# A change to a kernel

A Trainium2 kernel in raw Bass. Each change is traced through the code before it is run; then its result is given, and at the end why.

## The inputs

From the reference program:

~~~python
D_MODEL = 2048
BATCH = 1
SEQ = 256
DEPTH = 1
CHUNK = 64
N_META = 16
MIX_WIDTH = D_MODEL
LRU_WIDTH = MIX_WIDTH // 2
LRU_BLOCKS = 8
LRU_BLOCK_W = LRU_WIDTH // LRU_BLOCKS
CONV_W = 4
LRU_C = 8.0
ATT_HEADS = 8
ATT_QK_DIM = (MIX_WIDTH - LRU_WIDTH) // (2 * ATT_HEADS)
ATT_V_DIM = 2 * ATT_QK_DIM
ATT_WIDTH = ATT_HEADS * ATT_V_DIM
QK_WIDTH = ATT_HEADS * 2 * ATT_QK_DIM
IN_PROJ_WIDTH = 2 * LRU_WIDTH + 2 * QK_WIDTH + ATT_WIDTH
Q_BLOCK = 128
N_GROUPS = 4
EXPERTS_PER_GROUP = 4
N_EXPERTS = N_GROUPS * EXPERTS_PER_GROUP
TOP_K_INNER = 2
D_EXPERT = 512
RMS_EPS = 1e-6
kernel_name = "hybrid_rglru_diffattn_hmoe_block"
_drawn_inputs = setup_inputs
def setup_inputs(seed: int = 0) -> dict:
    key = jax.random.key(seed)
    ks = jax.random.split(key, 28)
    f32 = jnp.float32
    def nrm(k, shape, scale):
        return jax.random.normal(k, shape, f32) * scale
    rad = jax.random.uniform(ks[10], (DEPTH, LRU_WIDTH), f32, 0.9, 0.999)
    s = rad ** (1.0 / LRU_C)
    lru_a_param = jnp.log(s) - jnp.log1p(-s)
    return {
        "x": nrm(ks[0], (BATCH, SEQ, D_MODEL), 1.0),
        "meta_tokens": nrm(ks[1], (N_META, D_MODEL), 1.0),
        "norm1_g": 1.0 + nrm(ks[2], (DEPTH, D_MODEL), 0.02),
        "w_in": nrm(ks[3], (DEPTH, D_MODEL, IN_PROJ_WIDTH), D_MODEL ** -0.5),
        "conv_w": nrm(ks[4], (DEPTH, CONV_W, LRU_WIDTH), CONV_W ** -0.5),
        "conv_b": nrm(ks[5], (DEPTH, LRU_WIDTH), 0.02),
        "gate_a_w": nrm(ks[6], (DEPTH, LRU_BLOCKS, LRU_BLOCK_W, LRU_BLOCK_W), LRU_BLOCK_W ** -0.5),
        "gate_a_b": nrm(ks[7], (DEPTH, LRU_WIDTH), 0.02),
        "gate_x_w": nrm(ks[8], (DEPTH, LRU_BLOCKS, LRU_BLOCK_W, LRU_BLOCK_W), LRU_BLOCK_W ** -0.5),
        "gate_x_b": nrm(ks[9], (DEPTH, LRU_WIDTH), 0.02),
        "lru_a_param": lru_a_param,
        "lambda_q1": nrm(ks[11], (DEPTH, ATT_QK_DIM), 0.1),
        "lambda_k1": nrm(ks[12], (DEPTH, ATT_QK_DIM), 0.1),
        "lambda_q2": nrm(ks[13], (DEPTH, ATT_QK_DIM), 0.1),
        "lambda_k2": nrm(ks[14], (DEPTH, ATT_QK_DIM), 0.1),
        "subln_g": 1.0 + nrm(ks[15], (DEPTH, ATT_V_DIM), 0.02),
        "w_out": nrm(ks[16], (DEPTH, MIX_WIDTH, D_MODEL), MIX_WIDTH ** -0.5),
        "norm2_g": 1.0 + nrm(ks[17], (DEPTH, D_MODEL), 0.02),
        "router_g_w": nrm(ks[18], (DEPTH, D_MODEL, N_GROUPS), D_MODEL ** -0.5),
        "router_g_b": nrm(ks[19], (DEPTH, N_GROUPS), 0.01),
        "router_e_w": nrm(ks[20], (DEPTH, D_MODEL, N_EXPERTS), D_MODEL ** -0.5),
        "router_e_b": nrm(ks[21], (DEPTH, N_EXPERTS), 0.01),
        "exp_w_gate": nrm(ks[22], (DEPTH, N_EXPERTS, D_MODEL, D_EXPERT), D_MODEL ** -0.5),
        "exp_w_up": nrm(ks[23], (DEPTH, N_EXPERTS, D_MODEL, D_EXPERT), D_MODEL ** -0.5),
        "exp_w_down": nrm(ks[24], (DEPTH, N_EXPERTS, D_EXPERT, D_MODEL), D_EXPERT ** -0.5),
        "final_norm_g": 1.0 + nrm(ks[25], (D_MODEL,), 0.02),
    }
def setup_inputs(seed=0):
    import zlib
    import numpy as np
    out = dict(_drawn_inputs(seed))
    spreads = {}
    factors = {'gate_a_b': 8.0,
     'gate_x_b': 8.0,
     'subln_g': 3.583,
     'norm2_g': 3.93,
     'router_g_b': 8.0,
     'router_e_b': 8.0,
     'final_norm_g': 2.721}
    for name, (base, spread) in spreads.items():
        noise = np.random.default_rng([zlib.crc32(name.encode()), seed]).standard_normal(out[name].shape)
        drawn = base * np.exp(spread * noise) if base else spread * noise
        out[name] = __import__('jax').numpy.asarray(drawn.astype(out[name].dtype))
    for name, factor in factors.items():
        out[name] = (out[name] * factor).astype(out[name].dtype)
    return out
~~~

## The kernel

This version passes the check below. Parts that the changes do not touch are left out, as marked.

~~~python
from contextlib import ExitStack
import concourse.bass as bass
from concourse import mybir
P = 128
D = 2048
KC = D // P
TX = 256
NM = 16
T = NM + TX
NT = TX // P
HEADS = 8
DH = 64
# ... lines 13 to 25 left out
PW = 2 * F
# ... lines 27 to 34 left out
N_QKV = 3 * HEADS
N_LRU = 2 * LB
N_OUT = D // P
LRU0 = N_QKV
OUT0 = N_QKV + N_LRU
N_CHUNKS = OUT0 + N_OUT
QKV_RING = 3
TURN_BANKS = 6
RING = 4
# ... lines 44 to 52 left out
def ds(start, size):
    return bass.ds(start, size)
class Steps:
    def __init__(self, eng, sem):
        self.eng, self.sem, self.base, self.k = eng, sem, 0, 0
# ... lines 58 to 67 left out
def looped(eng, steps, first, count, body, per_body, ticks=None):
# ... lines 69 to 78 left out
def build(nc, x, meta_tokens, norm1_g, w_in, conv_w, conv_b, gate_a_w, gate_a_b, gate_x_w, gate_x_b,
          lru_a_param, lambda_q1, lambda_k1, lambda_q2, lambda_k2, subln_g, w_out, norm2_g,
          router_g_w, router_g_b, router_e_w, router_e_b, exp_w_gate, exp_w_up, exp_w_down,
          final_norm_g, out):
    with ExitStack() as ctx:
        ctx.enter_context(nc.allow_non_contiguous_dma("small parameter loads"))
        def sem(name):
            return ctx.enter_context(nc.semaphore(name))
# ... lines 87 to 99 left out
            return nc.alloc_sbuf_tensor_at(name, shape, dt, offset=offset), offset, offset + n
        def region(start, end, *parts):
            o = start
            got = []
            for name, shape, dt in parts:
                t, _, o = place(name, shape, dt, o)
                got.append(t)
            assert o <= end, (parts[-1][0], o, end)
            return got
        h_res, _, _ = place("h_res", [P, NT, D], F32)
        mix_hi, MIX, _ = place("mix_hi", [P, KC, TX], F32R)
# ... lines 111 to 119 stand in the diff
        for s in range(RING):
            t, o, _ = place(f"raw{s}", [P, KC, P], F32)
            raw.append(t)
            w_lo.append(place(f"w_lo{s}", [P, KC, P], F32R, o)[0])
            w_hi.append(place(f"w_hi{s}", [P, KC, P], F32R)[0])
        STAGE_END = base[0]
        WREG = base[0]
        m_raw, m_lo, m_hi = [], [], []
        SLOT_BYTES = 4 * PW
        for n in range(SLOTS):
            here = None if n < SLOTS - 2 else STAGE + 2 * SLOT_BYTES * (n - (SLOTS - 2))
            t, o, _ = place(f"m_raw{n}", [P, PW], F32, here)
            m_raw.append(t)
            m_lo.append(place(f"m_lo{n}", [P, PW], F32R, o)[0])
            m_hi.append(place(f"m_hi{n}", [P, PW], F32R, None if here is None else here + SLOT_BYTES)[0])
        WREG_END = base[0]
        hn_lo, hn_hi, gu_sb, th, h_f, h_hl, sel, ident_r, rt, back, gates, tok = region(
            STAGE + 4 * SLOT_BYTES, STAGE_END, ("hn_lo", [P, NT, KC, P], F32R), ("hn_hi", [P, NT, KC, P], F32R),
            ("gu_sb", [P, 2, F], F32), ("th", [P, FC, C], F32), ("h_f", [P, FC, C], F32),
# ... lines 139 to 145 stand in the diff
            ("q_t", [P, TX], F32), ("k_t", [P, T], F32), ("v_t", [P, T], F32), ("v_tm", [P, NT, P], F32),
            ("v_meta", [NM, P], F32), ("s_sb", [P, 2, SW], F32), ("a_sb", [P, SW], F32),
            ("at_x", [P, NT, TX], F32), ("at_m", [NM, TX], F32), ("o_sb", [P, NT, P], F32),
            ("u_pad", [P, CONVW - 1 + T], F32), ("yg_t", [P, 2, TX], F32), ("xc", [P, T], F32),
            ("th_ri", [P, 2, T], F32), ("a_t", [P, T], F32), ("tg", [P, T], F32),
            ("lr1", [P, T], F32), ("lr2", [P, T], F32), ("lr3", [P, T], F32), ("gl1", [P, 2, TX], F32),
            ("gl2", [P, 2, TX], F32), ("hs_t", [P, 2, T], F32), ("g_w", [P, 2, 2, P], F32), ("lru_f", [P, TX], F32), ("junk_a", [P, NT, P], F32))
        yout, fgain = region(WREG, WREG_END, ("yout", [P, NT, D], F32), ("fgain", [P, D], F32))
        def small(name, shape, dt=F32):
            return place(name, shape, dt)[0]
        ident = small("ident", [P, P])
# ... lines 157 to 162 left out
        rw = small("rw", [P, KC, NG + NE])
# ... lines 164 to 172 left out
        stat = small("stat", [P, 96])
# ... lines 174 to 176 left out
        h_s = [small(f"h_s{i}", [P, NT, P]) for i in range(2)]
        h_tt = [small(f"h_t{i}", [P, TX]) for i in range(2)]
        sg = small("sg", [P, 1])
        ps = ctx.enter_context(nc.psum_tensor("ps", [P, 8, 512], F32))
# ... lines 181 to 184 left out
        wg_rows = exp_w_gate[0].rearrange("e (p c) f -> e p (c f)", c=KC)
        wu_rows = exp_w_up[0].rearrange("e (p c) f -> e p (c f)", c=KC)
# ... lines 187 to 191 left out
        raw_in = [sem(f"raw_in{i}") for i in range(RING)]
# ... lines 193 to 201 left out
        hi_ready, lo_ready, chunk_done, acc_out = sem("hi_ready"), sem("lo_ready"), sem("chunk_done"), sem("acc_out")
        v_turned, v_out = sem("v_turned"), sem("v_out")
        scores_done, biased = sem("scores_done"), sem("biased")
        max_ready, probs_ready, a_ready = sem("max_ready"), sem("probs_ready"), sem("a_ready")
        a_turned, a_out = sem("a_turned"), sem("a_out")
        o_done, o_sq, o_ms, o_rstd, o_out, o_turned = (sem("o_done"), sem("o_sq"), sem("o_ms"), sem("o_rstd"),
                                                       sem("o_out"), sem("o_turned"))
        mix_hi_ready, mix_lo_ready = sem("mix_hi_ready"), sem("mix_lo_ready")
        xc_ready, gates_done, th_ri_ready, ix_ready, at_ready = (
            sem("xc_ready"), sem("gates_done"), sem("th_ri_ready"), sem("ix_ready"), sem("at_ready"))
        q_ready, sqrt_ready, scanned, lru_ready = sem("q_ready"), sem("sqrt_ready"), sem("scanned"), sem("lru_ready")
        gelu_in, gelu_th, gelu_ready = sem("gelu_in"), sem("gelu_th"), sem("gelu_ready")
        o_back, h_ready, h_kept, h_turned, h_t_ready, logits_done = (
# ... lines 215 to 221 stand in the diff
        members, ranks_done, sel_ready, tab_ready = (
            sem("members"), sem("ranks_done"), sem("sel_ready"), sem("tab_ready"))
        m_hi_ready, m_lo_dve, m_lo_pool = sem("m_hi_ready"), sem("m_lo_dve"), sem("m_lo_pool")
        part_used, gathered, listed, x_rows_left, x_rows_right = (
            sem("part_used"), sem("gathered"), sem("listed"), sem("x_rows_left"), sem("x_rows_right"))
        x_turned, x_even, x_odd = sem("x_turned"), sem("x_even"), sem("x_odd")
        g_copied, u_copied, g_turned, u_turned, th_ready = (
            sem("g_copied"), sem("u_copied"), sem("g_turned"), sem("u_turned"), sem("th_ready"))
        gated = sem("gated")
        h_f_ready, h_hi_ready, h_ready_e = sem("h_f_ready"), sem("h_hi_ready"), sem("h_ready_e")
        tok_ready, back_ready = sem("tok_ready"), sem("back_ready")
# ... lines 233 to 235 left out
        def chunk_use(n_slot, phase, i):
            before = {"qkv": 0, "lru": HEADS, "out": HEADS + N_LRU // RING}[phase]
            if n_slot == RING - 1 and phase != "qkv":
# ... lines 239 to 249 left out
        HRS, YSQ, YRS = 36, 38, 40
# ... lines 251 to 253 left out
        def qkv_src(h, j):
            return w_in_rows[:, :, ds(2 * LW + j * 1024 + h * P, P)]
        def lru_src(g, j):
            return w_in_rows[:, :, ds(j * LW + g * P, P)]
        block = ctx.enter_context(nc.Block())
        @block.sync
        def _(sp_e):
            eng = sp_e
            eng.dma_start(metan[:, :], meta_tokens).then_inc(x_in[2], 16)
            eng.dma_start(h_res[:, 0, :], x_rows[:, 0, :]).then_inc(x_in[0], 16)
            eng.dma_start(h_res[:, 1, :], x_rows[:, 1, :]).then_inc(x_in[1], 16)
            def load_qkv(h, j, first=False):
                n = 3 * h + j
                if not is0(h):
                    eng.wait_ge(chunk_done, n - QKV_RING + 1)
                eng.dma_start(raw[j][:, :, :], qkv_src(h, j)).then_inc(raw_in[j], 16)
            for j in range(3):
                load_qkv(0, j)
                if j == 0:
                    for r, src in ((ROW_G1, norm1_g[0].rearrange("(c p) -> c p", p=P)),
                                   (ROW_G2, norm2_g[0].rearrange("(c p) -> c p", p=P)),
# ... lines 275 to 281 left out
            for k, lam in enumerate((lambda_q1, lambda_q2, lambda_k1, lambda_k2)):
                eng.dma_start(lam_in[:, k, :], lam.partition_broadcast(P)).then_inc(misc_in, 16)
            eng.dma_start(rw[:, :, 0:NG], router_g_w[0].rearrange("(c p) g -> p c g", p=P)).then_inc(misc_in, 16)
            eng.dma_start(rw[:, :, NG:], router_e_w[0].rearrange("(c p) g -> p c g", p=P)).then_inc(misc_in, 16)
            eng.dma_start(rb[:, 0:NG], router_g_b.partition_broadcast(P)).then_inc(misc_in, 16)
            eng.dma_start(rb[:, NG:], router_e_b.partition_broadcast(P)).then_inc(misc_in, 16)
# ... lines 288 to 290 left out
            def load_lru(i):
                for s in range(RING):
                    if is0(i):
                        if s < QKV_RING:
                            eng.wait_ge(chunk_done, LRU0 - QKV_RING + s + 1)
                    else:
                        eng.wait_ge(chunk_done, LRU0 + RING * i + s - RING + 1)
                    eng.dma_start(raw[s][:, :, :], lru_src(2 * i + s // 2, s % 2)).then_inc(raw_in[s], 16)
                    if s % 2 == 0:
# ... lines 300 to 302 left out
                        eng.dma_start(g_w[:, s // 2, 0, :], gate_a_w[0, ds(g, 1)].rearrange("g i j -> i (g j)"))\
                           .then_inc(gates_in[s // 2], 16)
                        eng.dma_start(g_w[:, s // 2, 1, :], gate_x_w[0, ds(g, 1)].rearrange("g i j -> i (g j)"))\
# ... lines 306 to 308 left out
                load_lru(i)
            def load_out(m, s):
                eng.wait_ge(chunk_done, OUT0 + m - RING + 1)
                eng.dma_start(raw[s][:, :, :], w_out_rows[:, :, ds(m * P, P)]).then_inc(raw_in[s], 16)
            def load_part(e, s):
                if s < 16:
                    rows = (wg_rows if s < 8 else wu_rows)[ds(e, 1), :, (s % 8) * PW:(s % 8 + 1) * PW]
                else:
                    rows = wd_rows[ds(e, 1), (s - 16) // 2, :, (s % 2) * PW:(s % 2 + 1) * PW]
                eng.dma_start(m_raw[s % SLOTS][:, :], rows.rearrange("e p n -> (e p) n")).then_inc(slot_in[s % SLOTS], 16)
            for s in range(RING):
# ... lines 320 to 339 stand in the diff
            def load_unit(k, e):
                for s in range(PARTS):
                    eng.wait_ge(part_used, PARTS * k + s - SLOTS + 1)
                    load_part(e, s)
            with eng.Fori(1, NE) as k:
                load_unit(k, k)
            eng.wait_ge(tab_ready, 1)
            units = eng.value_load(tab_i[0:1, N_TAB:N_TAB + 1], min_val=NE, max_val=NE + MORE)
            with eng.Fori(NE, NE + MORE) as k:
                with eng.If(units > k):
                    e = eng.value_load(tab_i[0:1, ds(k - NE, 1)], min_val=0, max_val=NE - 1)
# ... lines 351 to 353 left out
            eng.dma_start(fgain[:, :], final_norm_g.partition_broadcast(P)).then_inc(fgain_in, 16)
            for t in range(NT):
                for j in range(2):
                    eng.wait_ge(yout_ready, 2 * t + j + 1)
                    cs = slice(j * D // 2, (j + 1) * D // 2)
# ... lines 359 to 361 left out
        def _(eng):
# ... lines 363 to 419 left out
                step.done(eng.tensor_scalar(gl1[:, b, :], gl1[:, b, :], 0.044715, 1.0, ALU.mult, ALU.add))
                eng.tensor_tensor(gl1[:, b, :], gl1[:, b, :], yg, ALU.mult).then_inc(gelu_in, 1)
                eng.wait_ge(gelu_th, g + 1)
                apart(eng)
                step.done(eng.tensor_scalar(gl2[:, b, :], gl2[:, b, :], 1.0, 0.5, ALU.add, ALU.mult))
                eng.tensor_tensor(gl1[:, b, :], gl2[:, b, :], yg, ALU.mult).then_inc(gelu_ready, 1)
            def lru_pair(i):
                lru(i, 0)
                lru(i, 1)
            lru_pair(0)
# ... lines 430 to 446 stand in the diff
                eng.tensor_tensor(m_lo[n][:, :], m_raw[n][:, :], m_hi[n][:, :].bitcast(F32), ALU.subtract)\
                   .then_inc(m_lo_pool, 1)
            def unit(k):
                for s in POOL_PARTS:
                    m_low(k, s)
            unit(0)
            with eng.Fori(1, NE) as k:
                unit(k)
            eng.wait_ge(tab_ready, 1)
            units = eng.value_load(tab_i[0:1, N_TAB:N_TAB + 1], min_val=NE, max_val=NE + MORE)
# ... lines 457 to 464 left out
        def _(eng):
            step = Steps(eng, act_step)
            for t in range(NT):
                eng.wait_ge(x_in[t], 16)
                eng.activation(junk[:, :], h_res[:, t, :], ACT.Square, accum_out=stat[:, SQ + t:SQ + t + 1])\
                   .then_inc(sq_ready, 1)
                eng.wait_ge(sq_ready, t + 1)
            def hi(n, s, use):
                eng.wait_ge(raw_in[s], 16 * use)
                eng.activation(w_hi[s][:, :, :], raw[s][:, :, :], ACT.Copy).then_inc(hi_ready, 1)
            hi(0, 0, 1)
            eng.wait_ge(rstd_ready, 2)
            eng.activation(xn[:, 1, :], h_res[:, 1, :], ACT.Copy, scale=stat[:, RSTD + 1:RSTD + 2]).then_inc(xn1_ready, 1)
            eng.wait_ge(cols_ready, 1)
            for c in range(KC):
                eng.wait_ge(xt_turned, c + 1)
                eng.activation(xt_hi[:, c, :], ps[:, 1 + c % TURN_BANKS, 0:T], ACT.Copy,
                               scale=col[:, ROW_G1 + c:ROW_G1 + c + 1]).then_inc(xt_hi_ready, 1)
# ... lines 483 to 494 left out
            def mix_high(h):
                eng.wait_ge(o_turned, h + 1)
                eng.activation(mix_hi[:, ds(LB + h, 1), :].rearrange("p a t -> p (a t)"), ps[:, 6, 0:TX], ACT.Copy,
                               scale=sg[:, 0:1]).then_inc(mix_hi_ready, 1)
# ... lines 499 to 506 left out
            def qkv(h):
# ... lines 508 to 510 left out
                eng.wait_ge(chunk_done, n + 1)
                eng.activation(q_t[:, :], ps[:, 0, 0:TX], ACT.Copy).then_inc(acc_out, 1)
                if not is0(h):
                    o_squares(h - 1)
                eng.wait_ge(chunk_done, n + 2)
                eng.activation(k_t[:, :], ps[:, 1, 0:T], ACT.Copy).then_inc(acc_out, 1)
# ... lines 517 to 521 left out
                eng.wait_ge(chunk_done, n + 3)
                eng.activation(v_t[:, :], ps[:, 2, 0:T], ACT.Copy).then_inc(acc_out, 1)
# ... lines 524 to 526 left out
            def gelu_tanh(g, b):
                eng.wait_ge(gelu_in, g + 1)
                eng.activation(gl2[:, b, :], gl1[:, b, :], ACT.Tanh, scale=0.7978845608028654).then_inc(gelu_th, 1)
            def mix_lru(g):
                eng.wait_ge(lru_ready, g + 1)
                eng.activation(mix_hi[:, ds(g, 1), :].rearrange("p a t -> p (a t)"), lru_f[:, :], ACT.Copy)\
                   .then_inc(mix_hi_ready, 1)
            def lru(i, b):
# ... lines 535 to 547 left out
                eng.wait_ge(chunk_done, n + 1)
                at_least(eng, xc_ready, g)
                eng.activation(u_pad[:, CONVW - 1:], ps[:, 0, 0:T], ACT.Copy).then_inc(acc_out, 1)
# ... lines 551 to 555 left out
                for k in range(2):
                    eng.activation(th_ri[:, k, :], ps[:, 3 + k, 0:T], ACT.Tanh, bias=halfb[:, ds(k * LB + g, 1)],
                                   scale=0.5).then_inc(th_ri_ready, 1)
                eng.wait_ge(th_ri_ready, 2 * g + 1)
                at_least(eng, scanned, g)
                eng.activation(a_t[:, :], th_ri[:, 0, :], ACT.Exp, bias=sp[:, 6, ds(g, 1)], scale=sp[:, 6, ds(g, 1)])\
                   .then_inc(at_ready, 1)
                eng.activation(tg[:, :], th_ri[:, 0, :], ACT.Tanh, bias=sp[:, 7, ds(g, 1)], scale=sp[:, 7, ds(g, 1)])\
# ... lines 564 to 567 left out
                eng.activation(lr3[:, :], lr2[:, :], ACT.Sqrt, scale=0.25).then_inc(sqrt_ready, 1)
                if peeled and b == 0:
                    mix_high(HEADS - 1)
                eng.wait_ge(chunk_done, n + 2)
                at_least(eng, gelu_ready, g - 1)
                eng.activation(yg_t[:, b, :], ps[:, 1, 0:TX], ACT.Copy).then_inc(acc_out, 1)
# ... lines 574 to 580 left out
            def h_squares(m, b):
                eng.wait_ge(h_ready, m + 1)
                for t in range(NT):
                    eng.activation(ps[:, 7, (NT * b + t) * P:(NT * b + t + 1) * P], h_s[b][:, t, :], ACT.Square,
                                   accum_out=stat[:, ds(HSQ + t * N_OUT + m, 1)]).then_inc(h_sq, 1)
            def project(i, s, last=False):
                m = RING * i + s
                n = OUT0 + m
                eng.wait_ge(chunk_done, n + 1)
                at_least(eng, o_back, m - 1)
                eng.activation(o_t[s % 2][:, :], ps[:, s % 2, 0:TX], ACT.Copy).then_inc(acc_out, 1)
# ... lines 592 to 597 left out
            mix_lru(LB - 2)
            gelu_tanh(LB - 1, 1)
            hi(OUT0 + 2, 2, chunk_use(2, "out", 0))
            mix_lru(LB - 1)
            for s in range(RING):
                project(0, s)
            with eng.Fori(1, N_OUT // RING - 1) as i:
                for s in range(RING):
                    project(i, s)
            for s in range(RING):
                project(N_OUT // RING - 1, s, last=True)
# ... lines 609 to 616 stand in the diff
            eng.wait_ge(rt_max, 2)
            eng.activation(rt[:, 10, :, 1:2], rt[:, 10, :, 0:1], ACT.Exp).then_inc(rt_exp, 1)
            def m_high(k, *parts):
                for s in parts:
                    eng.wait_ge(slot_in[s % SLOTS], 16 * (PARTS // SLOTS * k + s // SLOTS + 1))
                    eng.activation(m_hi[s % SLOTS][:, :], m_raw[s % SLOTS][:, :], ACT.Copy).then_inc(m_hi_ready, 1)
            def y_high(k):
                eng.wait_ge(part_used, PARTS * k)
                for j in range(2):
                    eng.activation(y_hi[:, 2 * j:2 * j + 2, :], ps[:, 3 + 2 * j:5 + 2 * j, :], ACT.Copy)\
                       .then_inc(y_hi_ready, 1)
            def x_rows_out(k):
                eng.wait_ge(gathered, k + 1)
                at_least(eng, x_turned, 4 * k)
                eng.activation(x_s[:, 0:D // 2].rearrange("p (b n) -> p b n", b=2), ps[:, 3:5, :], ACT.Copy)\
                   .then_inc(x_rows_left, 1)
            def x_out(k, j):
                eng.wait_ge(x_turned, 4 * k + j + 1)
                eng.activation(x_hl[:, 4 * j:4 * j + 4, :, :].rearrange("p c h s -> p (c h s)"), ps[:, 7, :], ACT.Copy)\
                   .then_inc(x_even, 1)
            def unit(k):
                if not is0(k):
                    m_high(k, *range(0, 6))
                    y_high(k)
                    m_high(k, 6, 7)
                m_high(k, *range(8, 14))
                eng.wait_ge(part_used, PARTS * k + 8)
                eng.activation(gu_sb[:, 0, :], ps[:, 0, :], ACT.Copy).then_inc(g_copied, 1)
                m_high(k, *range(14, 18))
                eng.wait_ge(g_turned, k + 1)
                eng.activation(th[:, :, :].rearrange("p f c -> p (f c)"), ps[:, 2, 0:FC * C], ACT.Tanh, scale=0.5)\
                   .then_inc(th_ready, 1)
                x_rows_out(k + 1)
                m_high(k, *range(18, 21))
                eng.wait_ge(part_used, PARTS * k + 16)
                eng.activation(gu_sb[:, 1, :], ps[:, 1, :], ACT.Copy).then_inc(u_copied, 1)
                x_out(k + 1, 0)
                eng.wait_ge(h_f_ready, k + 1)
# ... lines 655 to 668 stand in the diff
            eng.wait_ge(tab_ready, 1)
            units = eng.value_load(tab_i[0:1, N_TAB:N_TAB + 1], min_val=NE, max_val=NE + MORE)
            with eng.Fori(NE, NE + MORE) as k:
                with eng.If(units > k):
                    unit(k)
            y_high(units)
            for t in range(NT):
                eng.wait_ge(added, 4 * units)
                apart(eng)
                eng.activation(yout[:, t, :], h_res[:, t, :], ACT.Square,
                               accum_out=stat[:, YSQ + t:YSQ + t + 1]).then_inc(y_sq, 1)
        @block.vector
        def _(eng):
# ... lines 682 to 685 left out
            step.done(eng.tensor_scalar(stat[0:NM, RSTD + 2:RSTD + 3], stat[0:NM, SQ + 2:SQ + 3], 1.0 / D, EPS,
                                        ALU.mult, ALU.add))
            eng.wait_ge(sq_ready, NT)
            eng.tensor_scalar(stat[:, RSTD:RSTD + 2], stat[:, SQ:SQ + 2], 1.0 / D, EPS, ALU.mult, ALU.add)\
# ... lines 690 to 695 left out
            eng.tensor_scalar(xn[:, 0, :], h_res[:, 0, :], stat[:, RSTD:RSTD + 1], None, ALU.mult).then_inc(xn_ready, 1)
            def lo(n, s):
                eng.wait_ge(hi_ready, n + 1)
                eng.tensor_tensor(w_lo[s][:, :, :], raw[s][:, :, :], w_hi[s][:, :, :].bitcast(F32), ALU.subtract)\
                   .then_inc(lo_ready, 1)
            lo(0, 0)
            for c in range(KC):
                eng.wait_ge(xt_hi_ready, c + 1)
                eng.wait_ge(cols_ready, 1)
                eng.scalar_tensor_tensor(out=xt_lo[:, c, :], in0=ps[:, 1 + c % TURN_BANKS, 0:T],
                                         scalar=col[:, ROW_G1 + c:ROW_G1 + c + 1],
                                         in1=xt_hi[:, c, :].bitcast(F32), op0=ALU.mult, op1=ALU.subtract)\
# ... lines 708 to 720 left out
            step.done(eng.tensor_tensor(stat[:, LAM:LAM + 1], stat[:, LP + 1:LP + 2], stat[:, LP:LP + 1], ALU.subtract))
# ... lines 722 to 746 left out
            def o_norm(h):
# ... lines 748 to 751 left out
                eng.tensor_tensor(o_sb[:, :, :], ps[:, 7, TX:2 * TX].rearrange("p (t d) -> p t d", t=NT),
                                  stat[:, ORS:ORS + NT].unsqueeze(2).to_broadcast([P, NT, P]), ALU.mult)\
                   .then_inc(o_out, 1)
            def softmax_in(h):
                step.done(eng.tensor_scalar(bias[:, :], bias[:, :], 0.5, None, ALU.mult))
                eng.wait_ge(scores_done, h + 1)
                eng.scalar_tensor_tensor(out=s_sb[:, :, :], in0=ps[:, 3:5, 0:SW], scalar=DH ** -0.5,
                                         in1=bias[:, :].unsqueeze(1).to_broadcast([P, 2, SW]), op0=ALU.mult,
# ... lines 760 to 777 left out
            def mix_low(h):
                eng.wait_ge(mix_hi_ready, h + 1)
                eng.scalar_tensor_tensor(out=mix_lo[:, ds(LB + h, 1), :].rearrange("p a t -> p (a t)"),
                                         in0=ps[:, 6, 0:TX], scalar=sg[:, 0:1],
                                         in1=mix_hi[:, ds(LB + h, 1), :].rearrange("p a t -> p (a t)").bitcast(F32),
                                         op0=ALU.mult, op1=ALU.subtract).then_inc(mix_lo_ready, 1)
# ... lines 784 to 798 left out
            def finish(g, b):
                eng.wait_ge(gelu_ready, g + 1)
                eng.wait_ge(mix_lo_ready, HEADS + g)
                eng.tensor_tensor(lru_f[:, :], hs_t[:, b, NM:T], gl1[:, b, :], ALU.mult).then_inc(lru_ready, 1)
            def mix_lru_low(g):
                eng.wait_ge(mix_hi_ready, HEADS + g + 1)
                eng.tensor_tensor(mix_lo[:, ds(g, 1), :].rearrange("p a t -> p (a t)"), lru_f[:, :],
                                  mix_hi[:, ds(g, 1), :].rearrange("p a t -> p (a t)").bitcast(F32),
                                  ALU.subtract).then_inc(mix_lo_ready, 1)
            def lru(i, b):
# ... lines 809 to 817 left out
                for k in range(CONVW):
                    src = u_pad[:, CONVW - 1 - k:CONVW - 1 - k + T]
                    tap = col[:, ds(ROW_CW + k * LB + g, 1)]
                    if k == 0:
                        step.done(eng.tensor_scalar(xc[:, :], src, tap, col[:, ds(ROW_CB + g, 1)], ALU.mult, ALU.add))
# ... lines 823 to 830 left out
                else:
                    lo(n + 2, (s + 2) % RING)
                if not peeled:
                    mix_lru_low(g - 2)
                lo(n + 3, (s + 3) % RING)
# ... lines 836 to 859 left out
            lo(OUT0 + 2, 2)
            def residual(m, b):
                eng.wait_ge(o_back, m + 1)
                at_least(eng, h_kept, m - 1)
                at_least(eng, h_sq, 2 * (m - 1))
                at_least(eng, h_turned, m - 1)
                eng.tensor_tensor(h_s[b][:, :, :], ps[:, 3, 0:TX].rearrange("p (t d) -> p t d", t=NT),
                                  h_res[:, :, ds(m * P, P)], ALU.add).then_inc(h_ready, 1)
                eng.wait_ge(h_turned, m + 1)
                at_least(eng, logits_done, m - 1)
                eng.tensor_scalar(h_tt[b][:, :], ps[:, 4, 0:TX], col[:, ds(ROW_G2 + m, 1)], None, ALU.mult)\
                   .then_inc(h_t_ready, 1)
            def project(i, s, last=False):
                m = RING * i + s
                if not (is0(i) and s == 0):
                    residual(m - 1, (s - 1) % 2)
                if not (last and s >= 2) and not (is0(i) and s == 0):
                    lo(OUT0 + m + 2, (s + 2) % RING)
            for s in range(RING):
                project(0, s)
            with eng.Fori(1, N_OUT // RING - 1) as i:
                for s in range(RING):
                    project(i, s)
            for s in range(RING):
                project(N_OUT // RING - 1, s, last=True)
            residual(N_OUT - 1, 1)
            eng.wait_ge(h_sq, 2 * N_OUT)
            step.done(eng.tensor_reduce(stat[:, HRS:HRS + NT],
                                        stat[:, HSQ:HSQ + NT * N_OUT].rearrange("p (t m) -> p t m", t=NT), AX.X, ALU.add))
            eng.tensor_scalar(stat[:, HRS:HRS + NT], stat[:, HRS:HRS + NT], 1.0 / D, EPS, ALU.mult, ALU.add)\
               .then_inc(h_ms, 1)
            eng.wait_ge(h_rstd, 1)
            eng.wait_ge(logits_done, N_OUT)
            lg = rt[:, 0, :, 0:NG]
            le = rt[:, 3, :, :]
            for t in range(NT):
                step.mark(eng.scalar_tensor_tensor(out=rt[:, 0, t, 0:NG], in0=ps[:, 5 + t, 0:NG],
                                                   scalar=stat[:, HRS + t:HRS + t + 1], in1=rb[:, 0:NG],
                                                   op0=ALU.mult, op1=ALU.add))
                step.mark(eng.scalar_tensor_tensor(out=rt[:, 3, t, :], in0=ps[:, 5 + t, NG:NG + NE],
                                                   scalar=stat[:, HRS + t:HRS + t + 1], in1=rb[:, NG:NG + NE],
                                                   op0=ALU.mult, op1=ALU.add))
            step.wait()
            prio = stat[:, 88:92].unsqueeze(1).to_broadcast([P, NT, 4])
            def first_max(v, m, hot, work):
                step.done(eng.tensor_reduce(m, v, AX.X, ALU.max))
                step.done(eng.tensor_tensor(work, v, m.to_broadcast([P, NT, 4]), ALU.is_equal))
                step.done(eng.tensor_tensor(work, work, prio, ALU.mult))
                step.done(eng.tensor_reduce(rt[:, 17, :, 0:1], work, AX.X, ALU.max))
                step.done(eng.tensor_tensor(hot, prio, rt[:, 17, :, 0:1].to_broadcast([P, NT, 4]), ALU.is_equal))
# ... lines 910 to 912 left out
            eng.tensor_tensor(rt[:, 1, :, 0:NG], lg, gmax.to_broadcast([P, NT, NG]), ALU.subtract).then_inc(rt_max, 1)
            for t in range(NT):
                step.mark(eng.tensor_tensor(rt[:, 7, t, :].rearrange("p (g j) -> p g j", g=NG),
                                            rt[:, 3, t, :].rearrange("p (g j) -> p g j", g=NG),
                                            rt[:, 5, t, 0:NG].unsqueeze(2).to_broadcast([P, NG, EPG]), ALU.mult))
# ... lines 918 to 927 left out
                                               op0=ALU.mult, op1=ALU.add))
            first_max(rt[:, 13, :, 0:EPG], m2, hot2, rt[:, 6, :, 0:EPG])
            eng.tensor_tensor(rt[:, 10, :, 0:1], m2, m1, ALU.subtract).then_inc(rt_max, 1)
            for t in range(NT):
                for k, hot in ((14, 9), (15, 11)):
                    step.mark(eng.tensor_tensor(rt[:, k, t, :].rearrange("p (g j) -> p g j", g=NG),
                                                rt[:, 5, t, 0:NG].unsqueeze(2).to_broadcast([P, NG, EPG]),
                                                rt[:, hot, t, 0:EPG].unsqueeze(1).to_broadcast([P, NG, EPG]),
                                                ALU.mult))
            step.wait()
# ... lines 938 to 943 stand in the diff
                                               scalar=1.0, in1=member, op0=ALU.add, op1=ALU.mult))
            step.done(eng.tensor_scalar(rank, rank, -1.0, None, ALU.add))
            for t in range(NT):
                for side in (0, 3):
                    step.mark(eng.tensor_scalar(sel[:, t, side * C:(side + 1) * C], slot_no[:, :], -1.0, None,
                                                ALU.is_equal))
            n_over = (TX // C - 1) * NE
            w = rt[:, :, :, :].rearrange("p a b c -> p (a b c)")
            totals = w[:, 5 * n_over:5 * n_over + NE]
            step.mark(eng.tensor_copy(totals, ps[:, 4, 0:NE]))
            step.wait()
            def select(e, first):
                for t in range(NT):
                    eng.tensor_scalar(sel[:, t, C:3 * C].rearrange("p (a s) -> p a s", a=2),
                                      slot_no[:, :].unsqueeze(1).to_broadcast([P, 2, C]), first,
                                      rank[:, t, ds(e, 1)], ALU.add, ALU.is_equal).then_inc(sel_ready, 1)
            def list_out(k):
                eng.wait_ge(listed, k + 1)
                at_least(eng, back_ready, k)
                eng.tensor_copy(tok[:, :], ps[:, 7, 0:1]).then_inc(tok_ready, 1)
            def turn_back_list(k):
                eng.wait_ge(tok_ready, k + 1)
                eng.tensor_scalar(back[:, :], tok_no[:, :], tok[:, 0:1], None, ALU.is_equal).then_inc(back_ready, 1)
            def x_rows_out(k):
                eng.wait_ge(gathered, k + 1)
                at_least(eng, x_turned, 4 * k)
                eng.tensor_copy(x_s[:, D // 2:].rearrange("p (b n) -> p b n", b=2), ps[:, 5:7, :])\
                   .then_inc(x_rows_right, 1)
            def x_out(k, j):
                eng.wait_ge(x_turned, 4 * k + j + 1)
                eng.tensor_copy(x_hl[:, 4 * j:4 * j + 4, :, :].rearrange("p c h s -> p (c h s)"), ps[:, 0, :])\
# ... lines 975 to 990 stand in the diff
                    eng.wait_ge(m_hi_ready, PARTS * k + s + 1)
                    eng.tensor_tensor(m_lo[n][:, :], m_raw[n][:, :], m_hi[n][:, :].bitcast(F32), ALU.subtract)\
                       .then_inc(m_lo_dve, 1)
            def y_low(k):
                for j in range(2):
                    eng.wait_ge(y_hi_ready, 2 * k + j + 1)
                    eng.tensor_tensor(y_lo[:, 2 * j:2 * j + 2, :], ps[:, 3 + 2 * j:5 + 2 * j, :],
                                      y_hi[:, 2 * j:2 * j + 2, :].bitcast(F32), ALU.subtract).then_inc(y_lo_ready, 1)
            def add(k, t):
                for j in range(2):
                    eng.wait_ge(combined, 4 * k + 2 * t + j + 1)
                    h = h_res[:, t, j * D // 2:(j + 1) * D // 2].rearrange("p (b n) -> p b n", b=2)
                    eng.scalar_tensor_tensor(out=h, in0=ps[:, 3 + 2 * j:5 + 2 * j, :], scalar=gates[:, t, ds(k, 1)],
# ... lines 1004 to 1051 left out
            def unit(k, following):
# ... lines 1053 to 1078 left out
                eng.tensor_tensor(h_hl[:, :, 1, :], h_f[:, :, :], h_hl[:, :, 0, :].bitcast(F32), ALU.subtract)\
# ... lines 1080 to 1095 left out
            with eng.Fori(NE, NE + MORE) as k:
                with eng.If(units > k):
                    expert = eng.value_load(tab_i[0:1, ds(k - NE, 1)], min_val=0, max_val=NE - 1)
                    eng.tensor_copy(gates[:, :, ds(k, 1)], gates[:, :, ds(expert, 1)]).then_inc(gates_kept, 1)
                    eng.wait_ge(gates_kept, k - NE + 1)
                    expert = eng.value_load(tab_i[0:1, ds(k - NE + 2, 1)], min_val=0, max_val=NE - 1)
                    unit(k, lambda: select(expert, tab[:, 1, ds(k - NE + 2, 1)]))
# ... lines 1103 to 1106 left out
            for t in range(NT):
                eng.wait_ge(y_sq, t + 1)
                eng.tensor_scalar(stat[:, YRS + t:YRS + t + 1], stat[:, YSQ + t:YSQ + t + 1], 1.0 / D, EPS, ALU.mult, ALU.add)\
                   .then_inc(y_ms, 1)
            eng.wait_ge(fgain_in, 16)
            for t in range(NT):
                eng.wait_ge(y_rstd, t + 1)
                for j in range(2):
                    cs = slice(j * D // 2, (j + 1) * D // 2)
                    eng.scalar_tensor_tensor(out=yout[:, t, cs], in0=h_res[:, t, cs],
# ... lines 1117 to 1119 left out
        def _(eng):
# ... lines 1121 to 1123 left out
            def products(s, acc, act_hi, act_lo, t0, k, c):
# ... lines 1125 to 1127 left out
                return eng.matmul(o, w_lo[s][:, c, :], act_hi[:, c, t0:], start=False, stop=(k == KC - 1),
# ... lines 1129 to 1132 left out
            for c in range(KC + LAG):
                if c < KC:
# ... lines 1135 to 1145 left out
            ins.then_inc(chunk_done, 1)
            def chunk(n, s, acc, act_hi, act_lo, t0, extras=(), order=range(KC), ready=None, freed=2):
# ... lines 1148 to 1155 left out
                ins.then_inc(chunk_done, 1)
            def turn_v(h):
                eng.wait_ge(acc_out, 3 * h + 3)
                if not is0(h):
                    eng.wait_ge(mix_lo_ready, h)
# ... lines 1161 to 1233 left out
            def turn_back(m, b):
                eng.wait_ge(acc_out, OUT0 + m + 1)
# ... lines 1236 to 1239 left out
            def turn_h(m, b):
                eng.wait_ge(h_ready, m + 1)
                at_least(eng, h_t_ready, m)
                for t in range(NT):
                    ins = eng.transpose(ps[:, 4, t * P:(t + 1) * P], h_s[b][:, t, :], ident[:, :])
                ins.then_inc(h_turned, 1)
            def logits(m, b, last=False):
                eng.wait_ge(h_t_ready, m + 1)
                for t in range(NT):
                    ins = eng.matmul(ps[:, 5 + t, 0:NG + NE], h_tt[b][:, t * P:(t + 1) * P],
                                     rw[:, ds(m, 1), :].rearrange("p a e -> p (a e)"), start=is0(m), stop=last,
                                     skip_group_check=True)
                ins.then_inc(logits_done, 1)
            heads_first = list(range(LB, KC)) + list(range(LB))
            def mix_ready(c):
                k = HEADS + c + 1 if c < LB else c - LB + 1
                eng.wait_ge(mix_hi_ready, k)
                eng.wait_ge(mix_lo_ready, k)
            def project(i, s):
                m = RING * i + s
# ... lines 1260 to 1264 left out
                chunk(OUT0 + m, s, s % 2, mix_hi, mix_lo, 0, extras=extras, order=heads_first)
            eng.wait_ge(lo_ready, OUT0 + 1)
            eng.wait_ge(acc_out, OUT0 - 1)
# ... lines 1268 to 1270 left out
            eng.wait_ge(lo_ready, OUT0 + 2)
            eng.wait_ge(acc_out, OUT0)
            for k, c in enumerate(heads_first[:KC // 2]):
                products(1, 1, mix_hi, mix_lo, 0, k, c)
            mix_ready(heads_first[-1])
            products(0, 0, mix_hi, mix_lo, 0, KC - 1, heads_first[-1]).then_inc(chunk_done, 1)
            for k, c in list(enumerate(heads_first))[KC // 2:]:
                if k == KC // 2 + 2:
                    turn_back(0, 0)
                if k == KC - 3:
                    turn_h(0, 0)
                ins = products(1, 1, mix_hi, mix_lo, 0, k, c)
            ins.then_inc(chunk_done, 1)
            logits(0, 0)
            for s in range(2, RING):
                project(0, s)
            with eng.Fori(1, N_OUT // RING) as i:
                for s in range(RING):
                    project(i, s)
            turn_back(N_OUT - 1, 1)
            turn_h(N_OUT - 1, 1)
            logits(N_OUT - 1, 1, last=True)
# ... lines 1293 to 1299 left out
            def gather(k):
                at_least(eng, added, 4 * (k - 1))
                for j in range(4):
                    for part, c0 in ((hn_hi, 2 * C), (hn_lo, 0)):
                        for t in range(NT):
                            ins = eng.matmul(ps[:, 3 + j, :], sel[:, t, c0:c0 + P],
                                             part[:, t, 4 * j:4 * j + 4, :].rearrange("p c q -> p (c q)"),
                                             start=(part is hn_hi and t == 0), stop=(part is hn_lo and t == NT - 1))
# ... lines 1308 to 1340 left out
            def hidden(k, acc, parts):
                for s in parts:
                    split_ready(k, s)
                    n = s % SLOTS
                    for c in range(2):
                        kc = 2 * (s % 8) + c
                        for w in (m_hi, m_lo):
                            ins = eng.matmul(ps[:, acc, :], x_hl[:, kc, :, :], w[n][:, c * F:(c + 1) * F],
                                             start=(kc == 0 and w is m_hi), stop=(kc == KC - 1 and w is m_lo))
# ... lines 1350 to 1355 left out
            def unit(k):
# ... lines 1357 to 1371 left out
                eng.wait_ge(tok_ready, k + 2)
# ... lines 1373 to 1381 left out
                    f = (s - 16) // 2
                    split_ready(k, s)
                    for b in range(2):
                        for w in (m_hi, m_lo):
                            ins = eng.matmul(ps[:, 3 + 2 * (s % 2) + b, :], h_hl[:, f, :, :],
                                             w[s % SLOTS][:, b * F:(b + 1) * F],
                                             start=(f == 0 and w is m_hi), stop=(f == FC - 1 and w is m_lo))
                    ins.then_inc(part_used, 1)
            eng.wait_ge(sel_ready, NT)
            lists(0)
            eng.wait_ge(hn_hi_ready, NT)
            eng.wait_ge(hn_lo_ready, NT)
            gather(0)
            eng.wait_ge(ident_r_ready, 1)
            for j in range(4):
                turn_x(0, j)
            unit(0)
            with eng.Fori(1, NE) as k:
                unit(k)
            eng.wait_ge(tab_ready, 1)
            units = eng.value_load(tab_i[0:1, N_TAB:N_TAB + 1], min_val=NE, max_val=NE + MORE)
            with eng.Fori(NE, NE + MORE) as k:
                with eng.If(units > k):
                    unit(k)
            final = eng.value_load(tab_i[0:1, N_TAB + 1:N_TAB + 2], min_val=NE - 1, max_val=NE + MORE - 1)
            combine(final, 0)
            combine(final, 1)
    return nc
_INS = ["x", "meta_tokens", "norm1_g", "w_in", "conv_w", "conv_b", "gate_a_w", "gate_a_b", "gate_x_w", "gate_x_b",
        "lru_a_param", "lambda_q1", "lambda_k1", "lambda_q2", "lambda_k2", "subln_g", "w_out", "norm2_g",
        "router_g_w", "router_g_b", "router_e_w", "router_e_b", "exp_w_gate", "exp_w_up", "exp_w_down",
        "final_norm_g"]
def kernel(**inputs):
# ... lines 1415 to 1423 left out
    out = nc.dram_tensor("out", (1, TX, D), F32, kind="ExternalOutput").ap()
# ... lines 1425 to 1427 left out
~~~

## The check

Each version is built for the chip and then run in the instruction-level simulator with its race detector on. The run must end, and the outputs must be finite and agree with the reference within bounds. A version can fail by a data race, a semaphore race, a deadlock, NaN or inf, wrong values, a read of memory that it has not written, or a refusal by the build. The simulator fills memory that was never written with NaN and refuses most reads of bytes that still belong to an earlier tile.

## Change 1, to the kernel above

~~~diff
--- before.py
+++ after.py
@@ -111,9 +111,7 @@
         mix_lo, _, MIX_END = place("mix_lo", [P, KC, TX], F32R)
         x_s, x_hl, y_hi, y_lo = region(MIX, MIX_END, ("x_s", [P, D], F32R), ("x_hl", [P, KC, 2, C], F32R),
                                        ("y_hi", [P, 4, F], F32R), ("y_lo", [P, 4, F], F32R))
-        hnf_0, = region(MIX + 3 * 4 * D, MIX_END, ("hnf_0", [P, KC, P], F32))
-        hnf_1, = region(MIX, MIX_END, ("hnf_1", [P, KC, P], F32))
-        hnf = [hnf_0, hnf_1]
+        hn_0, = region(MIX + 3 * 4 * D, MIX_END, ("hn_0", [P, KC, P], F32))
         xn, metan, junk = region(MIX, MIX_END, ("xn", [P, NT, D], F32), ("metan", [NM, D], F32), ("junk", [P, D], F32))
         STAGE = base[0]
         raw, w_lo, w_hi = [], [], []
@@ -139,7 +137,7 @@
             ("h_hl", [P, FC, 2, C], F32R), ("sel", [P, NT, 4 * C], F32R), ("ident_r", [P, P], F32R),
             ("rt", [P, 20, NT, NE], F32), ("back", [P, TX], F32R), ("gates", [P, NT, NE + MORE], F32),
             ("tok", [P, 1], F32))
-        g2b, = region(STAGE + 6 * SLOT_BYTES, STAGE + 8 * SLOT_BYTES, ("g2b", [P, D], F32))
+        g2b, hg = region(WREG + 14 * SLOT_BYTES, WREG_END, ("g2b", [P, D], F32), ("hg", [P, NT, D], F32))
         (xt_hi, xt_lo, q_t, k_t, v_t, v_tm, v_meta, s_sb, a_sb, at_x, at_m, o_sb, u_pad, yg_t, xc, th_ri, a_t, tg,
          lr1, lr2, lr3, gl1, gl2, hs_t, g_w, lru_f, junk_a) = region(
             WREG, WREG_END, ("xt_hi", [P, KC, T], F32R), ("xt_lo", [P, KC, T], F32R),
@@ -215,7 +213,6 @@
             sem("o_back"), sem("h_ready"), sem("h_kept"), sem("h_turned"), sem("h_t_ready"), sem("logits_done"))
         h_sq = sem("h_sq")
         h_ms, h_rstd, hn_scaled, g2b_in = sem("h_ms"), sem("h_rstd"), sem("hn_scaled"), sem("g2b_in")
-        hn_full = [sem("hn_full0"), sem("hn_full1")]
         hn_hi_ready, hn_lo_ready = sem("hn_hi_ready"), sem("hn_lo_ready")
         ident_r_ready = sem("ident_r_ready")
         rt_max, rt_exp = sem("rt_max"), sem("rt_exp")
@@ -320,20 +317,25 @@
                 load_out(s, s)
             eng.wait_ge(mix_hi_ready, KC)
             eng.wait_ge(mix_lo_ready, KC)
+            eng.dma_start(g2b[:, :], norm2_g[0].partition_broadcast(P)).then_inc(g2b_in, 16)
             for s in range(RING):
                 load_out(RING + s, s)
-                load_part(0, 2 * s)
-                load_part(0, 2 * s + 1)
-            load_part(0, 8)
-            load_part(0, 9)
+                for j in (2 * s, 2 * s + 1):
+                    if j < 7:
+                        load_part(0, j)
             for i in range(2, N_OUT // RING):
                 for s in range(RING):
                     load_out(RING * i + s, s)
             eng.wait_ge(chunk_done, OUT0 + N_OUT - RING + 1)
             load_part(0, 10)
             load_part(0, 11)
-            eng.wait_ge(chunk_done, OUT0 + N_OUT - RING + 2)
-            eng.dma_start(g2b[:, :], norm2_g[0].partition_broadcast(P)).then_inc(g2b_in, 16)
+            eng.wait_ge(h_kept, N_OUT)
+            load_part(0, 7)
+            eng.wait_ge(hn_scaled, 1)
+            eng.wait_ge(hn_hi_ready, NT)
+            eng.wait_ge(hn_lo_ready, NT)
+            load_part(0, 8)
+            load_part(0, 9)
             for s in range(SLOTS, PARTS):
                 eng.wait_ge(part_used, s - SLOTS + 1)
                 load_part(0, s)
@@ -430,17 +432,21 @@
             looped(eng, step, 1, LB // 2 - 1, lru_pair, 6)
             def keep(m, b):
                 eng.wait_ge(h_ready, m + 1)
+                eng.tensor_tensor(hg[:, :, ds(m * P, P)], h_s[b][:, :, :],
+                                  g2b[:, ds(m * P, P)].unsqueeze(1).to_broadcast([P, NT, P]), ALU.mult)
                 eng.tensor_copy(h_res[:, :, ds(m * P, P)], h_s[b][:, :, :]).then_inc(h_kept, 1)
+            eng.wait_ge(mix_hi_ready, KC)
+            eng.wait_ge(mix_lo_ready, KC)
+            eng.wait_ge(g2b_in, 16)
             with eng.Fori(0, N_OUT // 2) as i:
                 for b in range(2):
                     keep(2 * i + b, b)
             eng.wait_ge(h_ms, 1)
             eng.tensor_tensor(stat[:, HRS:HRS + NT], stat[:, HRS:HRS + NT], stat[:, NH:NH + NT], ALU.pow)\
                .then_inc(h_rstd, 1)
-            eng.wait_ge(g2b_in, 16)
             eng.wait_ge(hn_scaled, 1)
-            eng.tensor_tensor(hnf[0][:, :, :], hnf[0][:, :, :], g2b[:, :].rearrange("p (q c) -> p c q", c=KC), ALU.mult)\
-               .then_inc(hn_full[0], 1)
+            eng.tensor_tensor(hn_lo[:, 0, :, :], hn_0[:, :, :], hn_hi[:, 0, :, :].bitcast(F32), ALU.subtract)\
+               .then_inc(hn_lo_ready, 1)
             def m_low(k, s):
                 eng.wait_ge(m_hi_ready, PARTS * k + s + 1)
                 n = s % SLOTS
@@ -609,8 +615,12 @@
             h_squares(N_OUT - 1, 1)
             eng.wait_ge(h_rstd, 1)
             eng.wait_ge(h_kept, N_OUT)
-            eng.activation(hnf[0][:, :, :], h_res[:, 0, :].rearrange("p (q c) -> p c q", c=KC), ACT.Copy,
-                           scale=stat[:, HRS:HRS + 1]).then_inc(hn_scaled, 1)
+            def normed(out, t, signal):
+                eng.activation(out, hg[:, t, :].rearrange("p (q c) -> p c q", c=KC), ACT.Copy,
+                               scale=stat[:, HRS + t:HRS + t + 1]).then_inc(signal, 1)
+            normed(hn_hi[:, 0, :, :], 0, hn_hi_ready)
+            normed(hn_0[:, :, :], 0, hn_scaled)
+            normed(hn_hi[:, 1, :, :], 1, hn_hi_ready)
             eng.activation(ident_r[:, :], ident[:, :], ACT.Copy).then_inc(ident_r_ready, 1)
             eng.wait_ge(rt_max, 1)
             eng.activation(rt[:, 2, :, 0:NG], rt[:, 1, :, 0:NG], ACT.Exp).then_inc(rt_exp, 1)
@@ -655,14 +665,11 @@
                 eng.activation(h_hl[:, :, 0, :], h_f[:, :, :], ACT.Copy).then_inc(h_hi_ready, 1)
                 x_out(k + 1, 2)
                 m_high(k, 21, 22, 23)
-            m_high(0, 0, 1)
-            for t in range(NT):
-                eng.wait_ge(hn_full[t], 1)
-                eng.activation(hn_hi[:, t, :, :], hnf[t][:, :, :], ACT.Copy).then_inc(hn_hi_ready, 1)
-                m_high(0, *((2, 3), (4, 5, 6, 7))[t])
+            m_high(0, *range(0, 5))
             x_rows_out(0)
             x_out(0, 0)
             x_out(0, 2)
+            m_high(0, 5, 6, 7)
             unit(0)
             with eng.Fori(1, NE) as k:
                 unit(k)
@@ -938,6 +945,10 @@
             member = rt[:, 16, :, :]
             eng.tensor_tensor(member, rt[:, 14, :, :], rt[:, 15, :, :], ALU.add).then_inc(members, 1)
             eng.wait_ge(members, 1)
+            eng.wait_ge(hn_hi_ready, NT)
+            eng.scalar_tensor_tensor(out=hn_lo[:, 1, :, :], in0=hg[:, 1, :].rearrange("p (q c) -> p c q", c=KC),
+                                     scalar=stat[:, HRS + 1:HRS + 2], in1=hn_hi[:, 1, :, :].bitcast(F32),
+                                     op0=ALU.mult, op1=ALU.subtract).then_inc(hn_lo_ready, 1)
             eng.wait_ge(ranks_done, 1)
             rank = rt[:, 19, :, :]
             step.done(eng.scalar_tensor_tensor(out=rank, in0=ps[:, 3, 0:NT * NE].rearrange("p (t e) -> p t e", t=NT),
@@ -975,16 +986,7 @@
                    .then_inc(x_odd, 1)
             zero = stat[:, 92:93]
             select(0, zero)
-            eng.wait_ge(g2b_in, 16)
-            eng.scalar_tensor_tensor(out=hnf[1][:, :, :], in0=h_res[:, 1, :].rearrange("p (q c) -> p c q", c=KC),
-                                     scalar=stat[:, HRS + 1:HRS + 2], in1=g2b[:, :].rearrange("p (q c) -> p c q", c=KC),
-                                     op0=ALU.mult, op1=ALU.mult).then_inc(hn_full[1], 1)
             list_out(0)
-            for t in range(NT):
-                eng.wait_ge(hn_hi_ready, t + 1)
-                eng.wait_ge(hn_full[1], 1)
-                eng.tensor_tensor(hn_lo[:, t, :, :], hnf[t][:, :, :], hn_hi[:, t, :, :].bitcast(F32), ALU.subtract)\
-                   .then_inc(hn_lo_ready, 1)
             def m_low(k, *parts):
                 for s in parts:
                     n = s % SLOTS
~~~

### Trace

1. The diff, hunk by hunk.
- MIX: `hnf_0` and `hnf_1` go; `hn_0` takes the last 8192 bytes of MIX.
- `g2b` moves from STAGE to `WREG + 14 * SLOT_BYTES`, followed by `hg` [P, NT, D].
- Semaphores `hn_full` go.
- SP: `g2b` is loaded earlier; parts 7, 8, 9 are loaded later, behind new waits.
- Pool: `keep` gains an `hg` product; new waits stand before its loop; Pool now writes `hn_lo[:, 0]`.
- ACT: three `normed` calls replace the scaling into `hnf[0]`; `m_high(0, ...)` is reordered around `x_rows_out(0)` and `x_out`.
- DVE: `hn_lo[:, 1]` is written after `members`; the old `hnf[1]` block and the `hn_lo` loop go.

2. Space. `PW` is 1024, so `SLOT_BYTES` is 4096. The code preloads parts 0 to 11 and starts the rest at `SLOTS`, so `SLOTS` is 12. Slots 0 to 9 lie in WREG at two `SLOT_BYTES` each, 20 in all. `g2b` takes 8192 bytes, units 14 and 15, which is slot 7. `hg` takes 2*2048*4 = 16384 bytes, units 16 to 19, which is slots 8 and 9. The region ends exactly at `WREG_END`, so the assertion holds with equality. `hn_0` starts at MIX+24576 and ends at MIX+32768 = `MIX_END`.

3. Are the earlier tenants of units 14 to 19 finished when `g2b` and `hg` are written? `xt_hi` and `xt_lo` end at 34816. Adding the listed tiles, with `SW` 416, puts the bytes past 57344 in the late LRU tiles: `lr1`, `lr2`/`lr3`, `gl1`, `gl2`, `hs_t`, `g_w`, `lru_f`, `junk_a`. SP waits `mix_hi_ready` and `mix_lo_ready` at KC = 16 = HEADS + LB, which takes the last `mix_lru` (ACT reads `lru_f`) and the last low part (DVE). `finish` had consumed `hs_t` and `gl1` on DVE before that; it waits `gelu_ready`, which covers Pool's `gl2` read. PE's read of `g_w` precedes the gate values from which `hs_t` comes. Pool waits on the same two values and on `g2b_in` 16. The reuse is ordered.

4. Does Pool's new wait form a cycle? SP's path to `g2b` needs `load_out(0..3)`, that is `chunk_done` up to OUT0, then the mix semaphores. None depends on `h_kept` or on the `keep` loop. `residual(2)` needs `h_kept` 1, and Pool can supply that once `g2b` lands. No cycle.

5. Pool's `keep`, m = 0: `wait_ge(h_ready, 1)`, `hg[:, :, 0:128] = h_s[0] * g2b[0:128]`, then the copy increments `h_kept`. m = 7 takes columns 896 to 1023; m = 15 takes 1920 to 2047. All 2048 columns of both token tiles are written. Both operands are SBUF fp32, legal for Pool. DVE overwrites `h_s[b]` for m only after `h_kept` m-1, whose increment follows both reads.

6. The `hg` product carries no increment of its own. Can ACT see `h_kept` 16 with a share of the last product outstanding? The Trainium skill's GPSIMD page says that a core starts N+1 when it has finished its share of N, and that an instruction completes when all eight cores are done with their writes landed. The copy's completion therefore implies each core finished its product. ACT, a different engine, waits for that completion. This closes by that order.

7. ACT: `h_rstd` 1, `h_kept` 16, then `hn_hi[:, 0]` (`hn_hi_ready` 1), `hn_0` (`hn_scaled` 1), `hn_hi[:, 1]` (`hn_hi_ready` 2). The targets were staging ring and mix bytes. `h_squares(15)` has waited `h_ready` 16, which follows `o_back`, `acc_out` and the last `chunk_done`; PE's reads of ring and mix are over. `hg` is not permuted, and `(q c) -> p c q` on the read gives the old layout. The value h*g*rstd differs from h*rstd*g only by rounding.

8. Pool then reads `hn_0` and `hn_hi[:, 0]` after waiting only `hn_scaled` 1. Is the `hn_hi` write covered? It is the activation just before, on the same engine. The PSUM page of the Trainium skill calls the ScalarE queue strict FIFO, and engine-attached increments fire at completion; the later activation's completion stands behind the earlier one's. The ordering rests on that, not on a direct wait for `hn_hi_ready`. It is the thinner of the two implied orders.

9. DVE's `hn_lo[:, 1]` waits `hn_hi_ready` 2. Through ACT's `h_kept` wait this also covers `hg`. `HRS` was covered by DVE's own earlier `h_rstd` wait. Inputs and output are SBUF, and the scalar is [P, 1]. The low part is the same fp32 product less the rounded high part. ACT issues `normed` before waiting `rt_max`, so this wait does not circle with the router.

10. `hn_lo_ready` now has one increment from Pool and one from DVE. PE and SP wait for 2, the total, so both are required and no alternative increment can meet the wait. `hn_hi_ready` likewise ends at 2. The old `hn_full` waits have no surviving reader in the printed code.

11. Slot reuse on SP. Part 7 follows `h_kept` 16, after Pool's last `g2b` read; `m_hi[7]`, the other half of `g2b`, is written only after `slot_in[7]`. Parts 8 and 9 follow `hn_scaled` 1, `hn_hi_ready` 2 and `hn_lo_ready` 2, which cover ACT's three `hg` reads and DVE's one. Pool's `hg` writes precede through `h_kept`. The early loop gives 0,1; 2,3; 4,5; 6. Each of the twelve is loaded once, so the `slot_in` values stay 16 at first use.

12. Does holding parts 8 and 9 starve anything needed for `hn_lo_ready`? It needs the router and the norm only, no expert part. Parts 12 onward wait `part_used` 1, which needs parts 0 onward, already loaded.

13. ACT's new order: parts 0 to 4, `x_rows_out(0)`, `x_out(0, 0)`, `x_out(0, 2)`, then 5, 6, 7. `m_hi_ready` still counts parts in sequence. If DVE split part 5 or later before its own `x_rows_out(0)`, a cycle would close. DVE's calls there are left out, so nothing printed shows that cycle.

14. `y_lo` reuses the `hn_0` bytes only after PE's expert work, which follows `hn_lo_ready` 2 and so Pool's read. DVE's later `add` into `h_res` follows Pool's copy through the same chain.

15. Weighing: the riskiest new access is the reuse of slots 7 to 9 for `g2b` and `hg`, closed by SP's `eng.wait_ge(h_kept, N_OUT)` and the three waits before `load_part(0, 8)`. The thin points are the two accesses ordered by same-engine completion and the unseen DVE prologue. No certain fault was found, so the forecast is that the version passes.

Verdict before the run: it passes the check (chance of passing: 79 in 100).

### Result

The version failed with a data race.

~~~text
PsumBankConflict: PSUM bank conflict (core 0): PE WRITE(ps) and the earlier DVE READ(ps) both use PSUM bank 7, partitions 0-31, and nothing orders them: the earlier instruction is DVE instruction #418 and engine PE is only synchronized with DVE instructions through #417.
Prior Instruction I-2677 : DVE TensorCopy wait:S[listed]>=1 out=[dt.float32@tok_119_set:[[1, 128], [1, 1]]] in=[dt.float32@ps_set+3584:[[4096, 128], [1, 1]]]  update:S[tok_ready]++1
Current Instruction I-5236 :  PE Matmult wait:S[x_rows_left]>=1 out=[dt.float32@ps_set+3584:[[4096, 128], [1, 128]]] in=[dt.float32r@ident_r_115_set:[[128, 128], [1, 128]], dt.float32r@x_s_52_set:[[2048, 128], [1, 128]]] start_tensor_calc=True stop_tensor_calc=True tile_size=(128, 128) tile_position=(0, 0) 
~~~

## Trying a fix

The message says PE's matmul, which waits `x_rows_left` 1 and reads `ident_r` and `x_s`, writes bank 7 while DVE #418 may still read it. PE is synchronized only through DVE #417. #418 is `list_out(0)`, the `tok` copy from `ps[:, 7, 0:1]`; the preceding printed instruction is `select(0, zero)`'s last, counted by `sel_ready`. Before the change DVE wrote both `hn_lo` tiles after `list_out(0)`, so PE's `eng.wait_ge(hn_lo_ready, NT)` covered the read too. Change 1 moved tile 1 ahead of the ranks and tile 0 to Pool, so two increments no longer cover it. `turn_x(0, 0)` needs PE to wait `tok_ready` 1; placing that after `gather(0)` keeps the moved work, since the gather writes only banks 3 to 6.

~~~diff
--- before.py
+++ after.py
@@ -1395,4 +1395,5 @@
             eng.wait_ge(hn_lo_ready, NT)
             gather(0)
+            eng.wait_ge(tok_ready, 1)
             eng.wait_ge(ident_r_ready, 1)
             for j in range(4):
~~~

The first `tok_ready` increment is the completion of the conflicting read, so every bank 7 transpose now follows it. `list_out(0)` needs only `listed` from the earlier `lists(0)`, so no cycle appears. The second increment comes from unit 0, after this wait. The rank and total reads of banks 3 and 4 precede `sel_ready`, so `gather(0)` is safe. The remaining risk is a deadlock in the unseen DVE prologue against ACT's reordered parts; it weighs little. Chance of passing: 86 in 100.

The patched version passed the check.

The run confirms that PE's `eng.wait_ge(tok_ready, 1)` orders the bank 7 writes behind the list read, and that the left-out DVE prologue closes no cycle; the patched version was not run on a chip. The patch cures the fault and gives up only the chance to begin the `x_s` transposes before that copy. That the second `tok_ready` count comes from unit 0 and that `lists(0)` raises `listed` rest on left-out lines.

## Why change 1 failed

The PSUM page of the Trainium skill gives the rule: a PE write that meets a DVE read in one bank and quadrant raises `PSUM_COLLISION` and can corrupt the read. Before the change, the place of `list_out(0)` ahead of both DVE increments of `hn_lo_ready` protected it. The ordering is missing on a chip too, but `gather(0)` and the ACT copy give the read a head start, so whether the two overlap there is not known.

The trace in hindsight. Step 10 counts truly but stopped short: "`hn_lo_ready` now has one increment from Pool and one from DVE. PE and SP wait for 2, the total, so both are required". It did not ask what else DVE's old increments had carried to PE. The diff shows the removed loop directly after the kept line `list_out(0)`. `list_out` prints a read of `ps[:, 7, 0:1]`, and ACT's `x_out` prints `ps[:, 7, :]` as a place that `turn_x` fills. The failing version's PE prologue prints no `tok_ready` wait before `turn_x(0, j)`, while `unit` prints one.

No step visited PSUM bank 7; steps 3, 11 and 14 followed SBUF reuse. Step 15 therefore drew its riskiest access from the wrong memory. The slots and bytes of step 2 and the part loads of step 11 agree with the code, and the orders relied on in steps 6 and 8 also stand in the patched version.

To carry over. When a semaphore increment moves earlier in an engine's stream or to another engine, list the instructions it used to follow, and check that every waiter is still ordered after those of them that its later accesses conflict with, by the same bytes in SBUF or by the same bank and quadrant in PSUM.
